# Sparse-attention stage: earlier index-query loads, full-depth two-pass score products, and a reworked softmax and value product

A Trainium2 kernel in Tile, reviewed for correctness before it was run.

## The reference

~~~python
import math
import jax, jax.numpy as jnp
from jax import lax
import numpy as np
D_MODEL = 1024
BATCH = 1
SEQ = 512
DEPTH = 1
MIX_W = 512
ATTN_HEADS = 8
ATTN_HEAD_DIM = 64
IDX_HEADS = 8
IDX_DIM = 64
TOPK_MAX = 256
Q_BLOCK = 128
N_BUCKETS = 32
MAX_DISTANCE = 128
RWKV_HEADS = 8
RWKV_HEAD_DIM = 64
LORA_DECAY = 64
LORA_ICLR = 64
LORA_GATE = 128
CONV_CH = 512
CONV_W = 3
D_FF = 2816
N_BRANCH = 3
NORM_EPS = 1e-6
GN_EPS = 64e-5
NEG_INF = -1e30
ATTN_COLS = 3 * MIX_W + IDX_HEADS * IDX_DIM + IDX_DIM + IDX_HEADS
RWKV_COLS = 3 * MIX_W + LORA_DECAY + LORA_ICLR + LORA_GATE
CONV_COLS = 3 * CONV_CH
GATE_COLS = N_BRANCH * D_MODEL
IN_COLS = ATTN_COLS + RWKV_COLS + CONV_COLS + GATE_COLS
kernel_name = 'hybrid_dsa_rwkv7_shortconv_block'
def split_cols(z, sizes):
    out, start = [], 0
    for n in sizes:
        out.append(z[..., start:start + n])
        start += n
    return out
def rmsnorm(x, g):
    xf = x.astype(jnp.float32)
    y = xf * lax.rsqrt(jnp.mean(xf * xf, axis=-1, keepdims=True) + NORM_EPS)
    return (y * g.astype(jnp.float32)).astype(x.dtype)
def token_shift(z):
    return jnp.pad(z, ((0, 0), (1, 0), (0, 0)))[:, :-1]
def causal_dwconv(z, w):
    s = z.shape[1]
    zp = jnp.pad(z, ((0, 0), (CONV_W - 1, 0), (0, 0)))
    return sum(zp[:, j:j + s] * w[:, j] for j in range(CONV_W))
def t5_bucket(dist):
    n = jnp.maximum(dist, 0)
    max_exact = N_BUCKETS // 2
    nf = jnp.maximum(n, 1).astype(jnp.float32)
    large = max_exact + (jnp.log(nf / max_exact) / math.log(MAX_DISTANCE / max_exact)
                         * (N_BUCKETS - max_exact)).astype(jnp.int32)
    large = jnp.minimum(large, N_BUCKETS - 1)
    return jnp.where(n < max_exact, n, large)
def dsa_attention(z_attn, positions, rel_bias):
    b, s, _ = z_attn.shape
    q, k, v, qi, ki, wi = split_cols(z_attn, (MIX_W, MIX_W, MIX_W, IDX_HEADS * IDX_DIM, IDX_DIM, IDX_HEADS))
    q = q.reshape(b, s, ATTN_HEADS, ATTN_HEAD_DIM)
    k = k.reshape(b, s, ATTN_HEADS, ATTN_HEAD_DIM)
    v = v.reshape(b, s, ATTN_HEADS, ATTN_HEAD_DIM)
    qi = qi.reshape(b, s, IDX_HEADS, IDX_DIM)
    wi = wi * IDX_HEADS ** -0.5
    n_keep = min(TOPK_MAX, s // 4)
    nb = s // Q_BLOCK
    s_idx = jnp.arange(s, dtype=jnp.int32)
    t_blocks = s_idx.reshape(nb, Q_BLOCK)
    gather = jax.vmap(lambda a, i: a[i])
    def to_blocks(a):
        return jnp.moveaxis(a.reshape((b, nb, Q_BLOCK) + a.shape[2:]), 1, 0)
    def one_block(args):
        q_b, qi_b, wi_b, pos_b, t_b = args
        sc = jnp.einsum('bqhd,bsd->bqsh', qi_b, ki) * IDX_DIM ** -0.5
        score = jnp.einsum('bqsh,bqh->bqs', jax.nn.relu(sc), wi_b).astype(jnp.float32)
        score = jnp.where(s_idx[None, None, :] <= t_b[None, :, None], score, NEG_INF)
        _, sel = lax.top_k(score, n_keep)
        k_sel = gather(k, sel)
        v_sel = gather(v, sel)
        logits = jnp.einsum('bqhd,bqkhd->bqhk', q_b, k_sel).astype(jnp.float32) * ATTN_HEAD_DIM ** -0.5
        dist = pos_b[:, :, None] - gather(positions, sel)
        bias = rel_bias[t5_bucket(dist)].astype(jnp.float32)
        logits = logits + jnp.moveaxis(bias, -1, 2)
        valid = (sel <= t_b[None, :, None])[:, :, None, :]
        p = jax.nn.softmax(jnp.where(valid, logits, NEG_INF), axis=-1)
        o = jnp.einsum('bqhk,bqkhd->bqhd', p.astype(v.dtype), v_sel)
        return o.reshape(b, Q_BLOCK, MIX_W)
    out = lax.map(one_block, (to_blocks(q), to_blocks(qi), to_blocks(wi), to_blocks(positions), t_blocks))
    return jnp.moveaxis(out, 0, 1).reshape(b, s, MIX_W)
def rwkv7_mix(z, mu, w0, w_up, a0, a_up, g_up, k_k, k_a, r_k, ln_w, ln_b):
    b, s, _ = z.shape
    f32 = jnp.float32
    z = z + (token_shift(z) - z) * mu
    r, k, v, wd, ad, gd = split_cols(z, (MIX_W, MIX_W, MIX_W, LORA_DECAY, LORA_ICLR, LORA_GATE))
    log_w = -jax.nn.softplus(-(w0 + jnp.tanh(wd) @ w_up).astype(f32)) - 0.5
    decay = jnp.exp(-jnp.exp(log_w))
    a_f = jax.nn.sigmoid((a0 + ad @ a_up).astype(f32))
    g = jax.nn.sigmoid(gd) @ g_up
    heads = lambda t: t.astype(f32).reshape(b, s, RWKV_HEADS, RWKV_HEAD_DIM)
    kk = heads(k * k_k)
    kk = kk / jnp.maximum(jnp.sqrt(jnp.sum(kk * kk, axis=-1, keepdims=True)), 1e-12)
    k_mod = k.astype(f32) * (1 + (a_f - 1) * k_a)
    r_h, w_h, k_h, v_h, a_h = heads(r), heads(decay), heads(k_mod), heads(v), heads(a_f)
    def step(state, inp):
        r_t, w_t, k_t, v_t, ka_t, kb_t = inp
        sa = jnp.einsum('bhij,bhj->bhi', state, ka_t)
        state = state * w_t[:, :, None, :] + sa[..., None] * kb_t[:, :, None, :] + v_t[..., None] * k_t[:, :, None, :]
        return state, jnp.einsum('bhij,bhj->bhi', state, r_t)
    tm = lambda t: jnp.moveaxis(t, 1, 0)
    s0 = jnp.zeros((b, RWKV_HEADS, RWKV_HEAD_DIM, RWKV_HEAD_DIM), f32)
    _, y = lax.scan(step, s0, (tm(r_h), tm(w_h), tm(k_h), tm(v_h), tm(-kk), tm(kk * a_h)))
    y = jnp.moveaxis(y, 0, 1)
    mean = jnp.mean(y, axis=-1, keepdims=True)
    var = jnp.mean(jnp.square(y - mean), axis=-1, keepdims=True)
    hn = (RWKV_HEADS, RWKV_HEAD_DIM)
    y = (y - mean) * lax.rsqrt(var + GN_EPS) * ln_w.astype(f32).reshape(hn) + ln_b.astype(f32).reshape(hn)
    y = y + jnp.sum(r_h * k_h * r_k.astype(f32).reshape(hn), axis=-1, keepdims=True) * v_h
    return (y.reshape(b, s, MIX_W) * g.astype(f32)).astype(z.dtype)
def conv_glu_ffn(h, w_up, conv_w, w_down):
    a, g = jnp.split(h @ w_up, 2, axis=-1)
    return (jax.nn.silu(causal_dwconv(a, conv_w)) * g) @ w_down
def setup_inputs(seed: int = 0) -> dict:
    key = jax.random.key(seed)
    ks = jax.random.split(key, 32)
    nrm = lambda k, shape, scale: jax.random.normal(k, shape, jnp.float32) * scale
    L = DEPTH
    return {
        'x': nrm(ks[0], (BATCH, SEQ, D_MODEL), 1.0),
        'c': nrm(ks[1], (BATCH, D_MODEL), 1.0),
        'positions': jnp.broadcast_to(jnp.arange(SEQ, dtype=jnp.int32), (BATCH, SEQ)),
        'rel_bias': nrm(ks[2], (N_BUCKETS, ATTN_HEADS), 0.5),
        'final_norm': 1.0 + nrm(ks[3], (D_MODEL,), 0.02),
        'ada_w': nrm(ks[4], (L, D_MODEL, 6 * D_MODEL), 0.5 * D_MODEL ** -0.5),
        'ada_b': nrm(ks[5], (L, 6 * D_MODEL), 0.02),
        'norm_mix': 1.0 + nrm(ks[6], (L, D_MODEL), 0.02),
        'w_in': nrm(ks[7], (L, D_MODEL, IN_COLS), D_MODEL ** -0.5),
        'rwkv_mu': jax.random.uniform(ks[8], (L, RWKV_COLS), jnp.float32),
        'rwkv_w0': jax.random.uniform(ks[9], (L, MIX_W), jnp.float32, -4.0, 0.0),
        'rwkv_w_up': nrm(ks[10], (L, LORA_DECAY, MIX_W), 0.1),
        'rwkv_a0': nrm(ks[11], (L, MIX_W), 0.1),
        'rwkv_a_up': nrm(ks[12], (L, LORA_ICLR, MIX_W), LORA_ICLR ** -0.5),
        'rwkv_g_up': nrm(ks[13], (L, LORA_GATE, MIX_W), LORA_GATE ** -0.5),
        'rwkv_k_k': 0.85 + nrm(ks[14], (L, MIX_W), 0.1),
        'rwkv_k_a': 1.0 + nrm(ks[15], (L, MIX_W), 0.1),
        'rwkv_r_k': nrm(ks[16], (L, MIX_W), 0.1),
        'rwkv_ln_w': 1.0 + nrm(ks[17], (L, MIX_W), 0.02),
        'rwkv_ln_b': nrm(ks[18], (L, MIX_W), 0.02),
        'sc_conv_w': nrm(ks[19], (L, CONV_CH, CONV_W), CONV_W ** -0.5),
        'w_branch': nrm(ks[20], (L, N_BRANCH, MIX_W, D_MODEL), MIX_W ** -0.5),
        'w_o': nrm(ks[21], (L, D_MODEL, D_MODEL), D_MODEL ** -0.5),
        'norm_ffn': 1.0 + nrm(ks[22], (L, D_MODEL), 0.02),
        'ffn_w_up': nrm(ks[23], (L, D_MODEL, 2 * D_FF), D_MODEL ** -0.5),
        'ffn_conv_w': nrm(ks[24], (L, D_FF, CONV_W), CONV_W ** -0.5),
        'ffn_w_down': nrm(ks[25], (L, D_FF, D_MODEL), D_FF ** -0.5),
    }
def reference(x, c, positions, rel_bias, final_norm, ada_w, ada_b, norm_mix, w_in,
              rwkv_mu, rwkv_w0, rwkv_w_up, rwkv_a0, rwkv_a_up, rwkv_g_up, rwkv_k_k, rwkv_k_a,
              rwkv_r_k, rwkv_ln_w, rwkv_ln_b, sc_conv_w, w_branch, w_o, norm_ffn,
              ffn_w_up, ffn_conv_w, ffn_w_down):
    b, s, _ = x.shape
    for l in range(DEPTH):
        mod = (c @ ada_w[l] + ada_b[l])[:, None, :]
        sh1, sc1, g1, sh2, sc2, g2 = jnp.split(mod, 6, axis=-1)
        h = rmsnorm(x, norm_mix[l]) * (1 + sc1) + sh1
        z = h @ w_in[l]
        z_attn, z_rwkv, z_conv, z_gate = split_cols(z, (ATTN_COLS, RWKV_COLS, CONV_COLS, GATE_COLS))
        o_attn = dsa_attention(z_attn, positions, rel_bias)
        o_rwkv = rwkv7_mix(z_rwkv, rwkv_mu[l], rwkv_w0[l], rwkv_w_up[l], rwkv_a0[l], rwkv_a_up[l],
                           rwkv_g_up[l], rwkv_k_k[l], rwkv_k_a[l], rwkv_r_k[l], rwkv_ln_w[l], rwkv_ln_b[l])
        c_b, c_c, c_x = split_cols(z_conv, (CONV_CH, CONV_CH, CONV_CH))
        o_conv = c_b * causal_dwconv(c_c * c_x, sc_conv_w[l])
        gates = jax.nn.sigmoid(z_gate).reshape(b, s, N_BRANCH, D_MODEL)
        merged = sum(gates[:, :, i] * (o @ w_branch[l, i]) for i, o in enumerate((o_attn, o_rwkv, o_conv)))
        x = x + g1 * (merged @ w_o[l])
        h = rmsnorm(x, norm_ffn[l]) * (1 + sc2) + sh2
        x = x + g2 * conv_glu_ffn(h, ffn_w_up[l], ffn_conv_w[l], ffn_w_down[l])
    return rmsnorm(x, final_norm)
_drawn_inputs = setup_inputs
def setup_inputs(seed=0):
    import zlib
    import numpy as np
    out = dict(_drawn_inputs(seed))
    spreads = {}
    factors = {'final_norm': 25.762,
     'norm_mix': 3.095,
     'rwkv_a0': 8.0,
     'rwkv_ln_w': 185.285,
     'rwkv_ln_b': 192.723,
     'norm_ffn': 14.762,
     'rel_bias': 6.006,
     'rwkv_w_up': 3.32,
     'rwkv_k_k': 7.395}
    for name, (base, spread) in spreads.items():
        noise = np.random.default_rng([zlib.crc32(name.encode()), seed]).standard_normal(out[name].shape)
        drawn = base * np.exp(spread * noise) if base else spread * noise
        out[name] = __import__('jax').numpy.asarray(drawn.astype(out[name].dtype))
    for name, factor in factors.items():
        out[name] = (out[name] * factor).astype(out[name].dtype)
    return out
~~~

## The kernel before

This version passed the check below.

Parts that the change does not touch are left out, as marked.

~~~python
import math
from contextlib import ExitStack
import numpy as np
import concourse.bass as bass
import concourse.tile as tile
from concourse import mybir
from concourse._compat import with_exitstack
F32 = mybir.dt.float32
F32R = mybir.dt.float32r
BF16 = mybir.dt.bfloat16
F16 = mybir.dt.float16
I32 = mybir.dt.int32
AF = mybir.ActivationFunctionType
ALU = mybir.AluOpType
AX = mybir.AxisListType
D, S, MIX, DFF = 1024, 512, 512, 2816
H, HD = 8, 64
N_BUCKETS, MAX_DISTANCE = 32, 128
N_KEEP = min(256, S // 4)
NORM_EPS, GN_EPS = 1e-6, 64e-5
NEG = -1e30
MARK = -3.0e38
C_ATT = 0
C_RWKV = 3 * MIX + 512 + 64 + 8
C_CONV = C_RWKV + 3 * MIX + 256
C_GATE = C_CONV + 3 * 512
K_AR, K_BO, K_CM, K_THR, K_JM = 0, 128, 256, 384, 385
N_CONST = 389
# ... lines 29 to 49 left out
def hybrid_block(ctx, tc, ins, out, consts, dbg=None, stop=99):
    nc = tc.nc
    PE, ACT, DVE, POOL, SP = nc.tensor, nc.scalar, nc.vector, nc.gpsimd, nc.sync
    sb = ctx.enter_context(tc.tile_pool(name="sb", bufs=1))
    pp = ctx.enter_context(tc.tile_pool(name="pp", bufs=1, space=bass.MemoryType.PSUM))
    def tap(name, ap):
        if dbg is not None and name in dbg:
            SP.dma_start(dbg[name], ap)
    def dram(name, offset, ap):
        t = ins[name]
        return bass.AP(tensor=t.tensor, offset=t.offset + offset, ap=ap)
    def mm_bank():
        return pp.tile([128, 512], F32, name="mm", tag="mm", bufs=3)
    def sd_bank():
        return pp.tile([128, 512], F32, name="sd", tag="sd", bufs=5)
    def T(name, shape, dt=F32, tag=None, bufs=1, pool=None):
        return (pool or sb).tile(shape, dt, name=name, tag=tag or name, bufs=bufs)
    def right_pool(name):
        es = ExitStack()
        es.pool = es.enter_context(tc.tile_pool(name=name, bufs=1, side="right", reuse_waits="tile"))
        return es
    def left_pool(name):
        es = ctx.enter_context(ExitStack())
        es.pool = es.enter_context(tc.tile_pool(name=name, bufs=1, reuse_waits="tile"))
# ... lines 74 to 115 left out
    def load_raw(shape, srcs, own=None):
        if own is None:
            raw = wp.pool.tile(shape, F32, name="wraw", tag="wraw", bufs=n_raw)
        else:
            raw = own[0].tile(shape, F32, name="xraw", tag="xraw", bufs=own[1])
# ... lines 121 to 123 left out
    def weights(name, base, ld, k0, kt, cols, own=None, raw_own=None):
# ... lines 125 to 132 left out
        with tc.high_priority(offset=4000):
            hi = pool.tile([128, kt, wid], F32R, name=tag + "hi", tag=tag + "hi", bufs=bufs)
            ACT.activation(hi, raw, AF.Copy)
            lo = pool.tile([128, kt, wid], F32R, name=tag + "lo", tag=tag + "lo", bufs=bufs)
# ... lines 137 to 248 left out
    pm = sd_bank()
    def h_chunk(step, acc, i):
        for g in range(2):
            o = 8 * g + step
# ... lines 253 to 259 left out
        return DVE.tensor_tensor(hT[1][:, step, :], x_, hT[0][:, step, :], op=ALU.subtract).ins
    def first_columns(step):
        if step < len(first_cols):
            w_first[step] = weights("w_in", 0, C_GATE + 3 * D, 0, 8, [(C_RWKV + first_cols[step] * 128, 128)],
# ... lines 264 to 349 left out
    for i, name in ((18, "rwkv_k_a"), (22, "rwkv_w0"), (26, "rwkv_a0")):
        DVE.tensor_scalar(rcol[:, i:i + 4], cv(name, 0, 4), 0.5, None, op0=ALU.mult)
    def mixed(dst, i):
        ps = z_first.pop(i) if i in z_first else z_col(C_RWKV + i * 128)
        ACT.activation(dst, ps, AF.Copy, scale=rcol[:, i:i + 1])
        DVE.scalar_tensor_tensor(dst[:, 1:], ps[:, :511], cv("rwkv_mu", i), dst[:, 1:], op0=ALU.mult, op1=ALU.add)
    lora_g = T("lora_g", [128, 512], pool=rl.pool)
    E_HALF = math.exp(-0.5)
    rw = right_pool("rw")
    AR = T("AR", [128, 4, 8, 2, 64], pool=rw.pool)
    HYL = T("HYL", [128, 32, 4, 64], pool=rw.pool)
    UV = T("UV", [128, 4, 8, 2, 64], pool=rw.pool)
    MV = T("MV", [128, 4, 8, 64], pool=rw.pool)
    LG = T("LG", [128, 32, 32], pool=rw.pool)
    pc = T("pc", [128, 4, 8], pool=rw.pool)
    blk = tc.dram_tile([2, 128, 32, 32], F32, name="blk")
    halves = [(slice(0, 64), slice(64, 128)), (slice(64, 128), slice(0, 64))]
    chunks = lambda t: t.rearrange("p (c t) -> p c t", t=64)
    ep = right_pool("ep")
    E = lambda name, shape, tag=None, bufs=1: T(name, shape, pool=ep.pool, tag=tag, bufs=bufs)
    up, lora = E("up", [128, 512]), E("lora", [128, 512])
# ... lines 371 to 374 left out
    mixed(lora_g, 13)
    ACT.activation(lora_g, lora_g, AF.Tanh, scale=0.5)
    DVE.tensor_scalar(lora_g, lora_g, 1.0, None, op0=ALU.add)
    keep = ep.pool.tile([128, 512], BF16, name="keep", tag="keep")
    DVE.memset(keep, 1.0)
    DVE.memset(keep[:, 0:512:64], 0.0)
    for p in range(4):
        i = p % 2
        if i == 0:
            a2, c2 = E("a", [128, 2, 512]), E("cs", [128, 2, 512])
            for pp_ in (p, p + 1):
                c = slice(pp_ * 128, (pp_ + 1) * 128)
                ps, ps2 = sd_bank(), sd_bank()
                PE.matmul(ps, up[0:64, c], lora[0:64], start=True, stop=True)
                PE.matmul(ps2, up[64:128, c], lora[64:128], start=True, stop=True)
                ACT.activation(c2[:, pp_ - p], ps, AF.Tanh, scale=0.5, bias=rcol[:, 22 + pp_:23 + pp_])
                DVE.tensor_scalar(c2[:, pp_ - p], c2[:, pp_ - p], 1.0, None, op0=ALU.add)
                ACT.activation(a2[:, pp_ - p], ps2, AF.Tanh, scale=0.5, bias=rcol[:, 26 + pp_:27 + pp_])
        a, cs = a2[:, i], c2[:, i]
        k, r, kn, km, P, iP = (E(n, [128, 512]) for n in ("k", "r", "kn", "km", "P", "iP"))
        DVE.tensor_tensor_scan(cs, keep, cs, 0.0, op0=ALU.mult, op1=ALU.add)
        ACT.activation(P, cs, AF.Exp, scale=-0.5 * E_HALF)
        ACT.activation(iP, cs, AF.Exp, scale=0.5 * E_HALF)
        DVE.tensor_copy(pc[:, p], chunks(P)[:, :, 63])
        mixed(k, 4 + p)
        ACT.activation(kn, k, AF.Square, scale=cv("rwkv_k_k", p))
        ps = sd_bank()
        for tb in range(4):
            PE.matmul(ps[:, 2 * tb:2 * tb + 2], kn[:, tb * 128:(tb + 1) * 128], bones[:, 0:128:64], start=True, stop=True)
        ss = T("kss", [128, 8], pool=rl.pool)
        DVE.tensor_scalar(ss, ps[:, :8], 1e-24, None, op0=ALU.max)
        rsqrt_bits(ss, 8)
        DVE.tensor_copy(km.rearrange("p (g j) -> p g j", j=64), ss.unsqueeze(2).to_broadcast([128, 8, 64]))
        ps = sd_bank()
        for tb in range(4):
            PE.transpose(ps[:, tb * 128:(tb + 1) * 128], km[:, tb * 128:(tb + 1) * 128], ident)
        DVE.scalar_tensor_tensor(kn, k, cv("rwkv_k_k", p), ps, op0=ALU.mult, op1=ALU.mult)
        DVE.tensor_scalar(km, a, rcol[:, 18 + p:19 + p], rcol[:, 14 + p:15 + p], op0=ALU.mult, op1=ALU.add)
        DVE.tensor_tensor(km, km, k, op=ALU.mult)
        A_, R_ = AR[:, p, :, 0, :], AR[:, p, :, 1, :]
# ... lines 415 to 417 left out
        BK = E("BK", [128, 8, 2, 64])
# ... lines 419 to 432 left out
        for w0 in range(0, 9, 4):
            n = min(4, 9 - w0)
            ps = sd_bank()
            for w in range(n):
                PE.transpose(ps[:, w * 128:(w + 1) * 128], vp[:, (w0 + w) * 64:(w0 + w) * 64 + 128], ident)
            v4 = ps.rearrange("p (w h d) -> p w h d", w=4, h=2)
            if w0 < 8:
                ACT.activation(UV[64:128, p, w0:w0 + n, 0, :], v4[64:128, :n, 0, :], AF.Copy)
            lo = 1 if w0 == 0 else 0
            ACT.activation(UV[0:64, p, w0 + lo - 1:w0 + n - 1, 1, :], v4[0:64, lo:n, 1, :], AF.Copy)
        LM = E("LM", [128, 8, 2, 64])
        for c0 in (0, 4):
            for hh in range(2):
# ... lines 446 to 450 left out
                v = ps.rearrange("p (u x t) -> p u x t", u=4, x=2)
                bc = lambda m: m.unsqueeze(1).to_broadcast([128, 4, 64])
                DVE.tensor_tensor(LM[:, c0:c0 + 4, hh, :], v[:, :, 0, :], bc(mask_l), op=ALU.mult)
                DVE.tensor_tensor(HYL[:, p * 8 + c0:p * 8 + c0 + 4, 1 + hh, :], v[:, :, 1, :], bc(mask_n), op=ALU.mult)
# ... lines 455 to 466 left out
        ACT.activation(MV[:, p], chunks(ps), AF.Copy)
        for eng, c in ((DVE, slice(0, 4)), (POOL, slice(4, 8))):
            eng.tensor_tensor(BK[:, c], BK[:, c], pc[:, p, c].unsqueeze(2).unsqueeze(2).to_broadcast([128, 4, 2, 64]), op=ALU.mult)
        for c0 in (0, 4):
            ps = sd_bank()
            for c in range(c0, c0 + 4):
                o = (c - c0) * 128
                PE.transpose(ps[:, o:o + 128], BK[:, c].rearrange("p a b -> p (a b)"), ident)
            ACT.activation(HYL[:, p * 8 + c0:p * 8 + c0 + 4, 0:4:3, :], ps.rearrange("p (u h d) -> p u h d", u=4, h=2), AF.Copy)
    ep.close()
    sp = right_pool("sp")
    X = lambda name, shape, tag=None, bufs=1: T(name, shape, pool=sp.pool, tag=tag, bufs=bufs)
    sub = X("sub", [128, 2, 32, 32])
# ... lines 480 to 484 left out
    for s_ in range(31):
        n, w = 31 - s_, s_ + 1
        t_ = st[:, :n * w].rearrange("p (a b) -> p a b", a=n)
        DVE.tensor_tensor(t_, Ls[:, s_, s_ + 1:].unsqueeze(2).to_broadcast([128, n, w]),
                          Ts[:, s_:s_ + 1, :w].to_broadcast([128, n, w]), op=ALU.mult)
        DVE.tensor_tensor(Ts[:, s_ + 1:, :w], Ts[:, s_ + 1:, :w], t_, op=ALU.add)
    Dm = X("Dm", [128, 32, 32])
# ... lines 492 to 494 left out
    TT = X("TT", [128, 32, 64], tag="sub")
# ... lines 496 to 498 left out
    for rnd in range(2):
        for u0 in (0, 16):
            ps = sd_bank()
            for u in range(u0, u0 + 16):
                for hh in range(2):
                    b = hh * 64
                    o = slice((u - u0) * 32, (u - u0) * 32 + 32)
                    if rnd == 0:
                        PE.matmul(ps[b + 32:b + 64, o], LG[b:b + 32, u, :], Dm[b:b + 32, u, :],
                                  start=True, stop=True, tile_position=(b, b + 32))
                    else:
                        PE.matmul(ps[b:b + 32, o], LG[b + 32:b + 64, u, :], TT[b + 32:b + 64, u, 32:64],
                                  start=True, stop=True, tile_position=(b + 32, b))
            for hh in range(2):
                q = slice(hh * 64 + 32 * (1 - rnd), hh * 64 + 32 * (1 - rnd) + 32)
                src = ps[q].rearrange("p (u s) -> p u s", u=16)
                if rnd == 0:
                    ACT.activation(LG[q, u0:u0 + 16, :], src, AF.Copy)
                else:
                    ACT.activation(TT[q, u0:u0 + 16, 32:64], src, AF.Copy)
    S_ = None
    for c in range(8):
        if c:
# ... lines 522 to 527 left out
            DVE.tensor_tensor(Xs, px[:, :256].rearrange("p (i d) -> p i d", i=4), MV[:, :, c, :], op=ALU.add)
        else:
            Xs = MV[:, :, 0, :]
        pu = sd_bank()
# ... lines 532 to 539 left out
        for p in range(4):
            for hh in range(2):
                o = (p * 2 + hh) * 64
                PE.matmul(ph[:, o:o + 64], HYL[:, p * 8 + c, 2 * hh:2 * hh + 2, :].rearrange("p a b -> p (a b)"),
                          UV[:, p, c, hh, :], start=(o == 0), stop=True, skip_group_check=True)
        ph4 = ph.rearrange("p (i h d) -> p i h d", i=4, h=2)
        if c < 7:
            Sn = X("S", [128, 4, 64], bufs=2)
            if c:
                Sp = X("Sp", [128, 4, 64], bufs=1)
                POOL.tensor_tensor(Sp, S_, pc[:, :, c:c + 1].to_broadcast([128, 4, 64]), op=ALU.mult)
            for hh in range(2):
                q = halves[hh][0]
                if c:
                    DVE.tensor_tensor(Sn[q], ph4[q, :, hh, :], Sp[q], op=ALU.add)
                else:
                    DVE.tensor_copy(Sn[q], ph4[q, :, hh, :])
        if c:
            for p in range(4):
                for hh in range(2):
                    q, z = halves[hh]
                    o = (p * 2 + hh) * 64
                    PE.matmul(ph[z, o:o + 64], AR[q, p, c, 1, :], S_[q, p, :], start=False, stop=True,
                              skip_group_check=True)
        for hh in range(2):
            z = halves[hh][1]
            ACT.activation(MV[z, :, c, :], ph4[z, :, hh, :], AF.Copy)
        if c < 7:
            S_ = Sn
    Y3 = MV.rearrange("p i c d -> p (i c) d")
    sq3 = UV[:, :, :, 0, :].rearrange("p i c d -> p (i c) d")
    gn = X("gn", [128, 2, 32])
    bc = lambda v: v.unsqueeze(2).to_broadcast([128, 32, 64])
    DVE.tensor_reduce(gn[:, 0], Y3, axis=AX.X, op=ALU.add)
    DVE.tensor_scalar(gn[:, 0], gn[:, 0], 1.0 / HD, None, op0=ALU.mult)
    DVE.tensor_tensor(Y3, Y3, bc(gn[:, 0]), op=ALU.subtract)
    ACT.activation(sq3, Y3, AF.Square)
    DVE.tensor_reduce(gn[:, 1], sq3, axis=AX.X, op=ALU.add)
    DVE.tensor_scalar(gn[:, 1], gn[:, 1], 1.0 / HD, GN_EPS, op0=ALU.mult, op1=ALU.add)
    rsqrt_bits(gn[:, 1], 32)
    DVE.tensor_tensor(Y3, Y3, bc(gn[:, 1]), op=ALU.mult)
    for p in range(4):
        ps = sd_bank()
        for c in range(8):
            for hh in range(2):
                q, z = halves[hh]
                PE.matmul(ps[q, c * 64:(c + 1) * 64], MV[z, p, c, :], ident[z, z], start=True, stop=True)
        t = X("yg", [128, 512], tag="st" if p % 2 else "Dm")
        ACT.activation(t, ps, AF.Identity, scale=cv("rwkv_ln_w", p), bias=cv("rwkv_ln_b", p))
        DVE.tensor_tensor(t, t, o_rw[:, p, :], op=ALU.add)
        ps = sd_bank()
        PE.matmul(ps, g_up[:, p * 128:(p + 1) * 128], lora_g, start=True, stop=True)
        DVE.scalar_tensor_tensor(o_rw[:, p, :], t, 0.5, ps, op0=ALU.mult, op1=ALU.mult)
    sp.close()
    rw.close()
    rl.close()
    tap("o_rwkv", o_rw)
    cw = T("cw", [128, 4, 3])
    POOL.dma_start(cw, dram("sc_conv_w", 0, [[3, 128], [384, 4], [1, 3]]))
    cvp = left_pool("cvp")
    o_cv = T("o_cv", [128, 4, 512], pool=cvp.pool)
    def conv3(dst, src, wts):
        ACT.activation(dst, src, AF.Copy, scale=wts[:, 2:3])
        DVE.scalar_tensor_tensor(dst[:, 1:], src[:, :511], wts[:, 1:2], dst[:, 1:], op0=ALU.mult, op1=ALU.add)
        DVE.scalar_tensor_tensor(dst[:, 2:], src[:, :510], wts[:, 0:1], dst[:, 2:], op0=ALU.mult, op1=ALU.add)
    for m in range(4):
        ps_c = z_col(C_CONV + 512 + m * 128)
        cc = wk()
        ACT.activation(cc, ps_c, AF.Copy)
        ps_x = z_col(C_CONV + 1024 + m * 128)
        DVE.tensor_tensor(cc, cc, ps_x, op=ALU.mult)
        cy = wk()
        conv3(cy, cc, cw[:, m, :])
        ps_b = z_col(C_CONV + m * 128)
        DVE.tensor_tensor(o_cv[:, m, :], cy, ps_b, op=ALU.mult)
    tap("o_conv", o_cv)
    adp = left_pool("adp")
    bi = right_pool("bi")
    posq = rel_pos("posq", [128, S], [(lambda t: t, dram("positions", 0, [[0, 128], [1, S]]))], pos0, bi.pool)
    bias_d = tc.dram_tile([4, 128, H, 4, 128], F32, name="bias_d")
    def bias_steps():
        for b in range(4):
            n = S - 128 * b
            stage = {}
            for half in range(2):
                mk = []
                for g in range(16):
                    gg = half * 16 + g
                    m_ = T("mk", [128, 512], F16, tag="mk", bufs=18, pool=bi.pool)
                    DVE.tensor_scalar(m_[:, :n], posq[:, b * 128:], thr[:, b, gg:gg + 1], None, op0=ALU.is_ge)
                    mk.append(m_)
                for qb in range(b, 4):
                    ps = sd_bank()
                    for g in range(16):
                        for i in range(2):
                            PE.matmul(ps[:, g * 32:(g + 1) * 32], mk[g][:, (qb - b) * 128:(qb - b + 1) * 128],
                                      dmat[:, i].rearrange("p j h -> p (j h)"), start=(i == 0), stop=(i == 1))
                    if half == 0:
                        stage[qb] = T("stage", [128, 8, 4, 2, 16], tag="stage", bufs=4, pool=bi.pool)
                    src = ps.rearrange("p (g j h) -> p h j g", g=16, j=4)
                    for hh in range(2):
                        ACT.activation(stage[qb][:, hh * 4:hh * 4 + 4, :, half, :], src[:, hh * 4:hh * 4 + 4], AF.Copy,
                                       scale=pw[:, 0:1])
                    if half == 1:
                        ACT.dma_start(bias_d[qb, :, :, b, :], stage[qb].rearrange("p h j t g -> p h (j t g)"))
                yield
    bias = bias_steps()
    z_att = tc.dram_tile([3, 4, 128, 2, 512], F32, name="z_att")
    z_ki = tc.dram_tile([64, 2, 512], F32, name="z_ki")
    z_wi = tc.dram_tile([8, 512], F32, name="z_wi")
    z_v = tc.dram_tile([4, 128, 512], F32, name="z_v")
    def split_out(dst, ps, scale):
        n = ps.shape[0]
        hi = T("wk", [128, 512], F32R, tag="wk", bufs=4)
        lo = T("wk", [128, 512], F32R, tag="wk", bufs=4)
        ACT.activation(hi[:n], ps, AF.Copy, scale=scale)
        DVE.scalar_tensor_tensor(lo[:n], ps, scale, hi[:n], op0=ALU.mult, op1=ALU.subtract)
        ACT.dma_start(dst[:, 0, :], hi[:n].bitcast(F32))
        SP.dma_start(dst[:, 1, :], lo[:n].bitcast(F32))
    def att_cols(c0, slot, scale):
        for i in range(4):
            if slot == 1:
                next(ada, None)
            if slot < 2:
                next(bias, None)
            split_out(z_att[slot, i], z_col(c0 + i * 128), scale)
    att_cols(C_ATT + 3 * MIX, 2, HD ** -0.5)
    ps = z_col(C_ATT + 4 * MIX, 72)
    split_out(z_ki, ps[0:64], 1.0)
    t = wk()
    ACT.activation(t[64:72], ps[64:72], AF.Copy, scale=H ** -0.5)
    ACT.dma_start(z_wi, t[64:72])
    att_cols(C_ATT, 0, HD ** -0.5)
    att_cols(C_ATT + MIX, 1, 1.0)
    for c in range(0, 512, 256):
        w = [w_in(C_ATT + 2 * MIX + c, 256, k0, 4) for k0 in (0, 4)]
        for t2 in range(2):
            ps = mm_bank()
            for i in range(2):
                for k in range(2):
                    mm_n(ps[:, i * 256:(i + 1) * 256], hT, 2 * t2 + i, w[k], 4 * k, k == 0, k == 1)
            t = wk()
            ACT.activation(t, ps, AF.Copy)
            ACT.dma_start(z_v[2 * t2:2 * t2 + 2, :, c:c + 256].rearrange("b p n -> p b n"),
                          t.rearrange("p (b n) -> p b n", b=2))
    bi.close()
    op_ = left_pool("op")
    def load_q(dst, z, t0, n):
        row = 2 * 512
        for hh in range(2):
            src = bass.AP(tensor=z.tensor, offset=z.offset + hh * 512 + t0, ap=[[row, 64], [64 * row + (1 - 2 * hh) * 512, 2], [1, n]])
            POOL.dma_start(dst[hh * 64:(hh + 1) * 64], src)
    def two_pass(ps, q, hh, q0, k_hi, k_lo, n):
        r = slice(hh * 64, hh * 64 + 64)
        PE.matmul(ps[:, :n], q[:, hh, q0:q0 + 128], k_hi[:, :n], start=True, stop=False)
        PE.matmul(ps[:, :n], q[r, hh, q0:q0 + 128], k_lo[r, :n], start=False, stop=True)
    att = right_pool("att")
    vtok = T("vtok", [128, 4, 512], pool=att.pool)
    sel = {0: cmask}
    for qb in range(1, 4):
        sel[qb] = T("sc", [128, (qb + 1) * 128], tag="sc%d" % qb, pool=att.pool)
    ix = right_pool("ix")
    qi = T("qi", [128, 4, 2, 384], F32R, pool=ix.pool)
    for i in range(4):
        load_q(qi[:, i], z_att[2, i], 128, 384)
    ki = T("ki", [128, 2, 512], F32R, pool=ix.pool)
    for hh in range(2):
        POOL.dma_start(ki[hh * 64:(hh + 1) * 64], z_ki)
    wiT = T("wiT", [8, 512], pool=ix.pool)
    SP.dma_start(wiT, z_wi)
    SP.dma_start(vtok, z_v.rearrange("b p n -> p b n"))
    wi = T("wi", [128, 4, 8], pool=ix.pool)
    ps = sd_bank()
    for tb in range(4):
        PE.transpose(ps[:, tb * 8:tb * 8 + 8], wiT[:, tb * 128:(tb + 1) * 128], ident[0:8, 0:8])
    DVE.tensor_copy(wi, ps[:, :32].rearrange("p (t h) -> p t h", h=8))
    for qb in range(1, 4):
        n = (qb + 1) * 128
        sc = sel[qb]
        for h in range(H):
            ps = sd_bank()
            two_pass(ps, qi[:, h // 2], h % 2, (qb - 1) * 128, ki[:, 0], ki[:, 1], n)
            rl_ = T("rl_", [128, 512], tag="rl_", bufs=2, pool=ix.pool)
            ACT.activation(rl_[:, :n], ps[:, :n], AF.Relu)
            if h == 0:
                DVE.tensor_scalar(sc, rl_[:, :n], wi[:, qb, h:h + 1], None, op0=ALU.mult)
            else:
                DVE.scalar_tensor_tensor(sc, rl_[:, :n], wi[:, qb, h:h + 1], sc, op0=ALU.mult, op1=ALU.add)
        POOL.affine_select(out=sc[:, qb * 128:], in_=sc[:, qb * 128:], pattern=[[-1, 128]], compare_op=ALU.is_ge,
                           fill=NEG, base=0, channel_multiplier=1)
        m8 = T("m8", [128, 8], tag="m8", bufs=2, pool=ix.pool)
        for _ in range(N_KEEP // 8):
            DVE.max(m8, sc)
            DVE.match_replace(sc, m8, sc, MARK)
        DVE.tensor_scalar(sc, sc, MARK, NEG, op0=ALU.not_equal, op1=ALU.mult)
        tap("selm%d" % qb, sc)
    ix.close()
    def o_pair():
        o = T("o", [128, 2, 4, 512], F32R, tag="o", pool=op_.pool)
        return o[:, 0], o[:, 1]
    o_at = T("o_at", [128, 4, 512], pool=op_.pool)
    sm = right_pool("sm")
    M = lambda name, shape, dt=F32, bufs=2: T(name, shape, dt, bufs=bufs, pool=sm.pool)
    for pr in range(4):
        q = M("qs", [128, 2, 512], F32R)
        load_q(q, z_att[0, pr], 0, 512)
        kh, kl = M("kh", [128, 2, 512], F32R), M("kl", [128, 512], F32R)
        for hh in range(2):
            POOL.dma_start(kh[hh * 64:(hh + 1) * 64], z_att[1, pr, :, 0, :].rearrange("(h r) t -> r h t", h=2))
        POOL.dma_start(kl, z_att[1, pr, :, 1, :])
        pT = M("pT", [128, 4, 640], bufs=1)
        for qb in range(4):
            n = (qb + 1) * 128
            bt = M("bt", [128, 2, 512])
            SP.dma_start(bt[:, :, :n], bias_d[qb, :, 2 * pr:2 * pr + 2, :qb + 1, :].rearrange("p h b s -> p h (b s)"))
            POOL.tensor_tensor(bt[:, :, :n], bt[:, :, :n], sel[qb].unsqueeze(1).to_broadcast([128, 2, n]), op=ALU.add)
            rs = M("rs", [128, 3, 2])
            lg = []
            for hh in range(2):
                ps = sd_bank()
                two_pass(ps, q, hh, qb * 128, kh[:, hh], kl, max(n, 256))
                lg.append(M("lg", [128, 512], bufs=3))
                DVE.tensor_tensor_reduce(lg[hh][:, :n], ps[:, :n], bt[:, hh, :n], 1.0, -3.0e38, op0=ALU.add, op1=ALU.max,
                                         accum_out=rs[:, 0, hh:hh + 1])
            DVE.tensor_scalar(rs[:, 1], rs[:, 0], -1.0, None, op0=ALU.mult)
            for hh in range(2):
                ACT.activation(lg[hh][:, :n], lg[hh][:, :n], AF.Exp, bias=rs[:, 1, hh:hh + 1], accum_out=rs[:, 2, hh:hh + 1])
            DVE.reciprocal(rs[:, 0], rs[:, 2])
            for hh in range(2):
                DVE.tensor_scalar(lg[hh][:, :n], lg[hh][:, :n], rs[:, 0, hh:hh + 1], None, op0=ALU.mult)
                pt = sd_bank()
                for b in range(qb + 1):
                    j = (b, qb - b)[hh]
                    PE.transpose(pt[:, j * 128:(j + 1) * 128], lg[hh][:, b * 128:(b + 1) * 128], ident)
                flat = pT.rearrange("p r q -> p (r q)")
                o, step = ((qb + 1) * 128, 640) if hh == 0 else ((3 - qb) * 640, 768)
                dst = bass.AP(tensor=flat.tensor, offset=flat.offset + o, ap=[list(flat.ap[0]), [step, qb + 1], [1, 128]])
                ACT.activation(dst, pt[:, :n].rearrange("p (b q) -> p b q", q=128), AF.Copy)
        po = sd_bank()
        for b in range(4):
            for hh in range(2):
                h = 2 * pr + hh
                PE.matmul(po[hh * 64:(hh + 1) * 64, b * 128:], vtok[:, b, h * 64:(h + 1) * 64],
                          pT[:, b, (b + 1) * 128:] if hh == 0 else pT[:, 3 - b, :(4 - b) * 128],
                          start=(b == 0), stop=(b == 3), skip_group_check=True)
        ACT.activation(o_at[:, pr, :], po, AF.Copy)
    sm.close()
    att.close()
    tap("o_attn", o_at)
    mg = left_pool("mg")
    merged = T("merged", [128, 8, 512], pool=mg.pool)
    fin = right_pool("fin")
    wo = right_pool("wo")
    wo_pair = lambda: tuple(T("mg_" + n, [128, 8, 512], F32R, pool=wo.pool) for n in ("hi", "lo"))
    mg_hl = wo_pair()
    def branch(i, o, first, last):
        for m2 in range(4):
            gate = []
            for m in range(2):
                ps = z_col(C_GATE + i * D + (m2 * 2 + m) * 128)
                sg = wk()
                if first:
                    ACT.activation(sg, ps, AF.Sigmoid)
                else:
                    ACT.activation(sg, ps, AF.Tanh, scale=0.5)
                for _ in range(4):
                    next(ada, None)
                gate.append(sg)
            for m in range(2):
                mm = m2 * 2 + m
                w = weights("w_branch", i * MIX * D, D, 0, 4, [(mm * 128, 128)])
                ps = mm_bank()
                mm_t(ps, w, o)
                dst = merged[:, mm, :]
                if first:
                    ACT.activation(dst, ps, AF.Copy, scale=2.0)
                    POOL.tensor_tensor(dst, dst, gate[m], op=ALU.mult)
                    continue
                DVE.scalar_tensor_tensor(gate[m], gate[m], 1.0, ps, op0=ALU.add, op1=ALU.mult)
                DVE.tensor_tensor(dst, dst, gate[m], op=ALU.add)
                if last:
                    ACT.activation(mg_hl[0][:, mm, :], dst, AF.Copy, scale=0.5)
                    DVE.scalar_tensor_tensor(mg_hl[1][:, mm, :], dst, 0.5, mg_hl[0][:, mm, :], op0=ALU.mult, op1=ALU.subtract)
    def split_o(src):
        o = o_pair()
        for c in range(4):
            ACT.activation(o[0][:, c, :], src[:, c, :], AF.Copy)
            DVE.tensor_tensor(o[1][:, c, :], src[:, c, :], o[0][:, c, :], op=ALU.subtract)
        return o
    branch(1, split_o(o_rw), True, False)
    branch(2, split_o(o_cv), False, False)
    lo_engine[0] = DVE
    branch(0, split_o(o_at), False, True)
    tap("merged", merged)
    mg.close()
# ... lines 835 to 839 left out
    tw = left_pool("tw")
    xw = right_pool("xw")
    ht = right_pool("ht")
    urgent = lambda: tc.high_priority(offset=9000)
    def row_bc(c0, pool):
        row = T("row%d" % c0, [128, D], pool=pool)
        for hf in range(2):
            ps = sd_bank()
            for c in range(4):
                PE.transpose(ps[:, c * 128:(c + 1) * 128], modc[:, c0 + hf * 4 + c:c0 + hf * 4 + c + 1].to_broadcast([128, 128]),
                             ident)
            ACT.activation(row[:, hf * 512:hf * 512 + 512], ps, AF.Copy)
        return row
    x1 = [T("x1", [128, D], bufs=4, pool=xw.pool) for _ in range(4)]
    for tb in range(4):
# ... lines 855 to 860 left out
    POOL.dma_start(fw, dram("ffn_conv_w", 0, [[3, 128], [384, 22], [1, 3]]))
    def residual(x, hf, bank, row, ss):
        c = slice(hf * 512, hf * 512 + 512)
        t = wk()
        with urgent():
            DVE.tensor_tensor(t, bank, row[:, c], op=ALU.mult)
            DVE.tensor_tensor(x[:, c], x[:, c], t, op=ALU.add)
            ACT.activation(t, x[:, c], AF.Square, accum_out=ss[:, hf:hf + 1])
    def rstd_tb(ss, tb):
        v = ss[:, 0:1]
# ... lines 871 to 873 left out
    N2 = 256
    k1, k2, t1, t2 = slice(0, 4), slice(4, 8), slice(0, N2), slice(N2, 512)
    h2 = T("h_hi", [128, 8, 512], F32R), T("h_lo", [128, 8, 512], F32R)
    blk_h = lambda r, t: tuple(h[:, r, t] for h in h2)
    cut = lambda w, r: tuple(x[:, r] for x in w)
    ws = ("s", 3)
    def pair(shape, src, ring=None):
        pool, tag, bufs = (wp.pool, "w", 3) if ring is None else (fs.pool,) + ring
        with tc.high_priority(offset=4000):
            hi, lo = (T(tag + n, shape, F32R, bufs=bufs, pool=pool) for n in ("hi", "lo"))
            ACT.activation(hi, src, AF.Copy)
            DVE.tensor_tensor(lo, src, hi, op=ALU.subtract)
        return hi, lo
    up, raw_a, raw_22 = {}, {}, {}
# ... lines 888 to 892 left out
    def up_s(m):
# ... lines 894 to 896 left out
        s12, s34 = T("fS", [128, 8, 128], pool=fs.pool), ra
        with tc.high_priority(offset=4000):
            POOL.tensor_tensor(s12[:, 0:4], a21, a22, op=ALU.add)
            POOL.tensor_tensor(s12[:, 4:8], s12[:, 0:4], a11, op=ALU.subtract)
# ... lines 901 to 906 left out
    def product(ps, w, b, first):
        for k in range(4):
            PE.matmul(ps, w[0][:, k], b[0][:, k], start=first and k == 0, stop=False, skip_group_check=True)
            PE.matmul(ps, w[0][:, k], b[1][:, k], start=False, stop=False, skip_group_check=True)
            PE.matmul(ps, w[1][:, k], b[0][:, k], start=False, stop=k == 3, skip_group_check=True)
    xbank, snap = {}, {}
    sn = lambda name: T(name, [128, N2], bufs=2 if name != "p1" else 4, pool=fs.pool)
    ahead = 2
    def x_first(m):
# ... lines 916 to 920 left out
    def x_second(m):
        product(xbank[m][:, :N2], up[m][2], b_of[2], False)
    def h_block(c, th, dst):
        ps = sd_bank()
        with urgent():
            for i in range(2):
                PE.transpose(ps[:, i * 128:(i + 1) * 128], xn[2 * th + i][:, c * 128:(c + 1) * 128], ident)
            ACT.activation(dst, ps[:, :N2], AF.Identity, scale=modc[:, 32 + c:33 + c], bias=modc[:, 24 + c:25 + c])
    def split_to(dst, c, src):
        with urgent():
            ACT.activation(dst[0][:, c], src, AF.Copy)
            DVE.tensor_tensor(dst[1][:, c], src, dst[0][:, c], op=ALU.subtract)
    banks = [mm_bank() for _ in range(3)] + [sd_bank() for _ in range(5)]
    def w_o(k0, hf, ring=None):
        raw = load_raw([128, 2, 512], [((lambda r: r), dram("w_o", k0 * 128 * D + hf * 512, [[D, 128], [128 * D, 2], [1, 512]]))])
        return pair([128, 2, 512], raw, ring)
    for k0 in (0, 2):
        for hf in range(2):
            w = w_o(k0, hf)
            for tb in range(4):
                mm_n(banks[tb * 2 + hf], mg_hl, tb, w, k0, k0 == 0, False)
    tail = {(k0, hf): w_o(k0, hf, ws if k0 + hf > 4 else None) for k0 in (4, 6) for hf in range(2)}
    plain = 2
    strs = [m for m in range(plain, 21) if (m - plain) % 3 < 2]
    w_plain = {(m, p): pair([128, 8, 128], up_raw(p * DFF + m * 128), ws if m == 1 else None) for m in range(plain) for p in range(2)}
    ss = T("ss2", [128, 4, 2], pool=fin.pool)
    x1_d = tc.dram_tile([4, 128, D], F32, name="x1_d")
# ... lines 948 to 950 left out
    for tb in range(4):
        for hf in range(2):
            for k0 in (4, 6):
                mm_n(banks[tb * 2 + hf], mg_hl, tb, tail[k0, hf], k0, False, k0 == 6)
            residual(x1[tb], hf, banks[tb * 2 + hf], g1, ss[:, tb])
        ACT.dma_start(x1_d[tb], x1[tb])
        tap("x1_%d" % tb, x1[tb])
        xn[tb] = T("xn", [128, D], pool=xw.pool) if tb == 3 else x1[tb]
        rstd = rstd_tb(ss[:, tb], tb)
        with urgent():
# ... lines 961 to 965 left out
    tq = wo_pair()
    for i, j in enumerate((5, 6, 7, 4)):
        b_of[j] = tuple(h.rearrange("p (i c) (x t) -> p i c x t", i=4, x=2)[:, i].rearrange("p c x t -> p (c x) t") for h in tq)
    p_plain = {k: (sd_bank() if k[0] == 1 else mm_bank()) for k in w_plain}
    def plain_half(t):
        for k in w_plain:
# ... lines 972 to 998 left out
    tw.close()
    ff = right_pool("ff")
    f = T("f", [128, 22, 512], pool=ff.pool)
    def plain_end(m, pa, pg):
# ... lines 1003 to 1009 left out
    last = None
    for n, m in enumerate(strs):
        m1, m2 = ([*strs, None, None][n + i] for i in (1, 2))
        if m2:
# ... lines 1014 to 1016 left out
        if m + 1 not in strs and m < 21:
            w_next = [pair([128, 8, 128], up_raw(p * DFF + (m + 1) * 128)) for p in range(2)]
        else:
            w_next = None
        w, p1 = up[m], snap.pop(m)
# ... lines 1022 to 1075 left out
    def w_down(m):
# ... lines 1077 to 1079 left out
        return pair([128, D], raw, ws if ring else None)
    def down(tb, hf, u, m, w, first=False, last=False):
        ps, c = banks[tb * 2 + hf], slice(hf * 512, hf * 512 + 512)
        hi, lo = (f_cols(x, m, tb) for x in u)
# ... lines 1084 to 1128 left out
_INS = ['x', 'c', 'positions', 'rel_bias', 'final_norm', 'ada_w', 'ada_b', 'norm_mix', 'w_in',
# ... lines 1130 to 1132 left out
def kernel(**inputs):
# ... lines 1134 to 1138 left out
    for name in _INS:
        a = np.ascontiguousarray(inputs[name])
        arrays["in_" + name] = a
        aps[name] = nc.dram_tensor("in_" + name, a.shape, mybir.dt.from_np(a.dtype), kind="ExternalInput").ap()
    k = shape_constants()
    arrays["shape_consts"] = k
    consts = nc.dram_tensor("shape_consts", k.shape, F32, kind="ExternalInput").ap()
    out = nc.dram_tensor("out_dram", (1, S, D), F32, kind="ExternalOutput").ap()
# ... lines 1147 to 1151 left out
~~~

## The change

The change opens the attention and indexer pools before the bias pool, so the indexer operands can be fetched while the remaining attention columns are projected. It runs both score passes over all 128 contraction rows, which also adds the low-by-low term. The softmax takes a running minimum of the negated logits as its bias. The value product is formed token-major from unnormalised weights, scaled by the reciprocal sum, and transposed once per block into `o_at`.

~~~diff
--- before.py
+++ after.py
@@ -613,8 +613,10 @@
         ps_b = z_col(C_CONV + m * 128)
         DVE.tensor_tensor(o_cv[:, m, :], cy, ps_b, op=ALU.mult)
     tap("o_conv", o_cv)
     adp = left_pool("adp")
+    att = right_pool("att")
+    ix = right_pool("ix")
     bi = right_pool("bi")
     posq = rel_pos("posq", [128, S], [(lambda t: t, dram("positions", 0, [[0, 128], [1, S]]))], pos0, bi.pool)
     bias_d = tc.dram_tile([4, 128, H, 4, 128], F32, name="bias_d")
     def bias_steps():
@@ -624,9 +626,9 @@
             for half in range(2):
                 mk = []
                 for g in range(16):
                     gg = half * 16 + g
-                    m_ = T("mk", [128, 512], F16, tag="mk", bufs=18, pool=bi.pool)
+                    m_ = T("mk", [128, 512], F16, tag="mk", bufs=16, pool=bi.pool)
                     DVE.tensor_scalar(m_[:, :n], posq[:, b * 128:], thr[:, b, gg:gg + 1], None, op0=ALU.is_ge)
                     mk.append(m_)
                 for qb in range(b, 4):
                     ps = sd_bank()
@@ -662,14 +664,31 @@
                 next(ada, None)
             if slot < 2:
                 next(bias, None)
             split_out(z_att[slot, i], z_col(c0 + i * 128), scale)
+    def load_q(dst, z, t0, n):
+        row = 2 * 512
+        for hh in range(2):
+            src = bass.AP(tensor=z.tensor, offset=z.offset + hh * 512 + t0, ap=[[row, 64], [64 * row + (1 - 2 * hh) * 512, 2], [1, n]])
+            POOL.dma_start(dst[hh * 64:(hh + 1) * 64], src)
     att_cols(C_ATT + 3 * MIX, 2, HD ** -0.5)
     ps = z_col(C_ATT + 4 * MIX, 72)
     split_out(z_ki, ps[0:64], 1.0)
     t = wk()
     ACT.activation(t[64:72], ps[64:72], AF.Copy, scale=H ** -0.5)
     ACT.dma_start(z_wi, t[64:72])
+    vtok = T("vtok", [128, 4, 512], pool=att.pool)
+    sel = {0: cmask}
+    for qb in range(1, 4):
+        sel[qb] = T("sc", [128, (qb + 1) * 128], tag="sc%d" % qb, pool=att.pool)
+    qi = T("qi", [128, 4, 2, 384], F32R, pool=ix.pool)
+    for i in range(4):
+        load_q(qi[:, i], z_att[2, i], 128, 384)
+    ki = T("ki", [128, 2, 512], F32R, pool=ix.pool)
+    for hh in range(2):
+        POOL.dma_start(ki[hh * 64:(hh + 1) * 64], z_ki)
+    wiT = T("wiT", [8, 512], pool=ix.pool)
+    POOL.dma_start(wiT, z_wi)
     att_cols(C_ATT, 0, HD ** -0.5)
     att_cols(C_ATT + MIX, 1, 1.0)
     for c in range(0, 512, 256):
         w = [w_in(C_ATT + 2 * MIX + c, 256, k0, 4) for k0 in (0, 4)]
@@ -683,31 +702,11 @@
             ACT.dma_start(z_v[2 * t2:2 * t2 + 2, :, c:c + 256].rearrange("b p n -> p b n"),
                           t.rearrange("p (b n) -> p b n", b=2))
     bi.close()
     op_ = left_pool("op")
-    def load_q(dst, z, t0, n):
-        row = 2 * 512
-        for hh in range(2):
-            src = bass.AP(tensor=z.tensor, offset=z.offset + hh * 512 + t0, ap=[[row, 64], [64 * row + (1 - 2 * hh) * 512, 2], [1, n]])
-            POOL.dma_start(dst[hh * 64:(hh + 1) * 64], src)
     def two_pass(ps, q, hh, q0, k_hi, k_lo, n):
-        r = slice(hh * 64, hh * 64 + 64)
         PE.matmul(ps[:, :n], q[:, hh, q0:q0 + 128], k_hi[:, :n], start=True, stop=False)
-        PE.matmul(ps[:, :n], q[r, hh, q0:q0 + 128], k_lo[r, :n], start=False, stop=True)
-    att = right_pool("att")
-    vtok = T("vtok", [128, 4, 512], pool=att.pool)
-    sel = {0: cmask}
-    for qb in range(1, 4):
-        sel[qb] = T("sc", [128, (qb + 1) * 128], tag="sc%d" % qb, pool=att.pool)
-    ix = right_pool("ix")
-    qi = T("qi", [128, 4, 2, 384], F32R, pool=ix.pool)
-    for i in range(4):
-        load_q(qi[:, i], z_att[2, i], 128, 384)
-    ki = T("ki", [128, 2, 512], F32R, pool=ix.pool)
-    for hh in range(2):
-        POOL.dma_start(ki[hh * 64:(hh + 1) * 64], z_ki)
-    wiT = T("wiT", [8, 512], pool=ix.pool)
-    SP.dma_start(wiT, z_wi)
+        PE.matmul(ps[:, :n], q[:, hh, q0:q0 + 128], k_lo[:, :n], start=False, stop=True)
     SP.dma_start(vtok, z_v.rearrange("b p n -> p b n"))
     wi = T("wi", [128, 4, 8], pool=ix.pool)
     ps = sd_bank()
     for tb in range(4):
@@ -742,13 +741,13 @@
     M = lambda name, shape, dt=F32, bufs=2: T(name, shape, dt, bufs=bufs, pool=sm.pool)
     for pr in range(4):
         q = M("qs", [128, 2, 512], F32R)
         load_q(q, z_att[0, pr], 0, 512)
-        kh, kl = M("kh", [128, 2, 512], F32R), M("kl", [128, 512], F32R)
-        for hh in range(2):
-            POOL.dma_start(kh[hh * 64:(hh + 1) * 64], z_att[1, pr, :, 0, :].rearrange("(h r) t -> r h t", h=2))
-        POOL.dma_start(kl, z_att[1, pr, :, 1, :])
-        pT = M("pT", [128, 4, 640], bufs=1)
+        kh, kl = M("kh", [128, 2, 512], F32R), M("kl", [128, 2, 512], F32R)
+        for i, k in enumerate((kh, kl)):
+            for hh in range(2):
+                POOL.dma_start(k[hh * 64:(hh + 1) * 64], z_att[1, pr, :, i, :].rearrange("(h r) t -> r h t", h=2))
+        o_tok = M("o_tok", [128, 4, 128], bufs=1)
         for qb in range(4):
             n = (qb + 1) * 128
             bt = M("bt", [128, 2, 512])
             SP.dma_start(bt[:, :, :n], bias_d[qb, :, 2 * pr:2 * pr + 2, :qb + 1, :].rearrange("p h b s -> p h (b s)"))
@@ -756,33 +755,31 @@
             rs = M("rs", [128, 3, 2])
             lg = []
             for hh in range(2):
                 ps = sd_bank()
-                two_pass(ps, q, hh, qb * 128, kh[:, hh], kl, max(n, 256))
+                two_pass(ps, q, hh, qb * 128, kh[:, hh], kl[:, hh], max(n, 256))
                 lg.append(M("lg", [128, 512], bufs=3))
-                DVE.tensor_tensor_reduce(lg[hh][:, :n], ps[:, :n], bt[:, hh, :n], 1.0, -3.0e38, op0=ALU.add, op1=ALU.max,
+                DVE.tensor_tensor_reduce(lg[hh][:, :n], ps[:, :n], bt[:, hh, :n], -1.0, 3.0e38, op0=ALU.add, op1=ALU.min,
                                          accum_out=rs[:, 0, hh:hh + 1])
-            DVE.tensor_scalar(rs[:, 1], rs[:, 0], -1.0, None, op0=ALU.mult)
+                ACT.activation(lg[hh][:, :n], lg[hh][:, :n], AF.Exp, bias=rs[:, 0, hh:hh + 1], scale=-1.0,
+                               accum_out=rs[:, 1, hh:hh + 1])
+            DVE.reciprocal(rs[:, 2], rs[:, 1])
+            po = sd_bank()
             for hh in range(2):
-                ACT.activation(lg[hh][:, :n], lg[hh][:, :n], AF.Exp, bias=rs[:, 1, hh:hh + 1], accum_out=rs[:, 2, hh:hh + 1])
-            DVE.reciprocal(rs[:, 0], rs[:, 2])
-            for hh in range(2):
-                DVE.tensor_scalar(lg[hh][:, :n], lg[hh][:, :n], rs[:, 0, hh:hh + 1], None, op0=ALU.mult)
                 pt = sd_bank()
                 for b in range(qb + 1):
-                    j = (b, qb - b)[hh]
-                    PE.transpose(pt[:, j * 128:(j + 1) * 128], lg[hh][:, b * 128:(b + 1) * 128], ident)
-                flat = pT.rearrange("p r q -> p (r q)")
-                o, step = ((qb + 1) * 128, 640) if hh == 0 else ((3 - qb) * 640, 768)
-                dst = bass.AP(tensor=flat.tensor, offset=flat.offset + o, ap=[list(flat.ap[0]), [step, qb + 1], [1, 128]])
-                ACT.activation(dst, pt[:, :n].rearrange("p (b q) -> p b q", q=128), AF.Copy)
+                    PE.transpose(pt[:, b * 128:(b + 1) * 128], lg[hh][:, b * 128:(b + 1) * 128], ident)
+                pT = M("pT", [128, 512])
+                ACT.activation(pT[:, :n], pt[:, :n], AF.Copy)
+                h = 2 * pr + hh
+                for b in range(qb + 1):
+                    PE.matmul(po[:, hh * 64:(hh + 1) * 64], pT[:, b * 128:(b + 1) * 128], vtok[:, b, h * 64:(h + 1) * 64],
+                              start=(b == 0), stop=(b == qb))
+            DVE.tensor_tensor(o_tok[:, qb].rearrange("p (h d) -> p h d", h=2), po[:, :128].rearrange("p (h d) -> p h d", h=2),
+                              rs[:, 2].unsqueeze(2).to_broadcast([128, 2, 64]), op=ALU.mult)
         po = sd_bank()
-        for b in range(4):
-            for hh in range(2):
-                h = 2 * pr + hh
-                PE.matmul(po[hh * 64:(hh + 1) * 64, b * 128:], vtok[:, b, h * 64:(h + 1) * 64],
-                          pT[:, b, (b + 1) * 128:] if hh == 0 else pT[:, 3 - b, :(4 - b) * 128],
-                          start=(b == 0), stop=(b == 3), skip_group_check=True)
+        for qb in range(4):
+            PE.transpose(po[:, qb * 128:(qb + 1) * 128], o_tok[:, qb], ident)
         ACT.activation(o_at[:, pr, :], po, AF.Copy)
     sm.close()
     att.close()
     tap("o_attn", o_at)
~~~

## The check

The check is the build for the chip, then a run in the instruction-level simulator with its race detector on. The run must end, and the outputs must be finite and agree with the reference within bounds. The ways it can end:

A. it passes
B. a data race: two accesses to the same memory (SBUF, PSUM or DRAM) that nothing orders, a PSUM bank conflict among them
C. a semaphore race: a wait that different increments can meet, or an increment or clear that is not ordered with a wait and can change what the wait sees
D. deadlock or hang: instructions wait on each other for ever, whether the build finds the cycle, the simulator stops, or the run times out
E. NaN or inf turns up in an output or on the way
F. wrong values: finite, but they differ from the reference by more than the check allows
G. a read of memory that was never written or still holds another tile's data, or an access out of bounds
H. the build refuses the kernel: no space, an operand or instruction that the hardware rules do not allow, or a check of the builder such as low-precision accumulation
I. the chip stops the program with an error

## The review, before the run

**Sign trick in the softmax (least trusted).** `tensor_tensor_reduce(..., -1.0, 3.0e38, op0=ALU.add, op1=ALU.min)` must scale before it reduces.
- If it does, `lg` is -(score+bias) and `rs[:, 0]` is -max. `Exp` with `scale=-1.0` and that bias then gives exp(logit-max).
- Masked entries become +1e30, which is below the 3.0e38 seed, and exponentiate to 0. Each row keeps at least one unmasked key, so the sum is at least about 1.
- If the reduction saw unscaled values, the minimum would be -1e30, every exponential 0, and the reciprocal infinite.
- The old call used scale 1.0 and cannot distinguish the two readings. However, the scaled output is likely the natural input of the reduction.

**Score layouts.** `load_q` puts head 0's high part in rows 0–63 and low part in rows 64–127 of `q[:, 0]`. For `q[:, 1]` the halves are swapped.
- A 128-row product therefore needs the key part duplicated on both halves.
- `kl` is now `[128, 2, 512]` and is loaded like `kh`, with `i` selecting the part. `kl[:, hh]` holds head hh's low part twice.
- `ki` was already duplicated, with `ki[:, 1]` as the low part.
- The sum is (qh+ql)(kh+kl), more exact than before. The F32-to-F32R loads stay on POOL, which the Trainium skill's page "DMA: Bandwidth & Descriptors" requires for casts.

**PSUM groups in `po`.** Head 0 uses columns 0–63 and head 1 uses 64–127 of one bank, each with `start=(b == 0)`.
- The page "PSUM — Partial Sum Buffer" says a start clears bits over the whole bank but keeps data.
- Head 0's group is earlier in code order. Its matmuls become ready with `pT` of head 0, before head 1's transposes and copy.
- The unchanged bias code runs 16 two-matmul groups per bank in this way.

**Bank count.** The first writes in a block are two score banks, `pt`, `po`, `pt`. `po` waits only for one more `pt`, and five `sd` slots are available. The final `po` per pair is written after every block's banks can drain. There is no cycle.

**Slots.** `lg` has 3 slots for 2 per block, `pT` 2, `rs` 2, and `o_tok` 1 per pair. `mk` drops to 16, exactly the 16 live masks of one half. The next half waits for the previous half's matmuls, which need nothing from the next half. Eight `next(bias)` calls match the eight yields.

**Value product.** `pT` is keys × queries and stationary; `vtok` is keys × 64 and moving. The output is queries × 64.
- The scale is `rs[:, 2]` broadcast to `[128, 2, 64]`, with one PSUM input.
- Transposing `o_tok[:, qb]` yields (head, d) rows × 128 queries, the layout `o_at[:, pr, :]` had before.
- `rs[:, 1]` is fully written by both `accum_out`s before `reciprocal`.

**Early loads.** All four `z_att[2]` tiles, `z_ki` and `z_wi` are written before the new POOL loads in code order. These are DRAM tiles with tracked dependencies, and the same access pattern through `z.tensor` was already used. Later writes touch `z_att[0]` and `z_att[1]`. `vtok` is still loaded after `z_v`.

**Pools.** Closing order is `bi`, `ix`, `sm`, `att`, which is last-in first-out. Growing a lower pool under an open one has precedent: `kss` is created in `rl.pool` with `ep` open.

**Space.**
- `att` is about 12.5 KiB, `ix` 22 KiB, and `bi` 34 KiB plus any scratch in `rel_pos`. With `cvp` at 8 KiB this is about 77 KiB above the common tiles.
- The merge phase already holds `cvp` 8, `op` 24, `mg` 16 and `wo` 32, about 80 KiB.
- The `sm` pool is unchanged in total: `kl` gains 4 KiB, while `pT` goes from 10 to 4 KiB and `o_tok` adds 2 KiB. It reaches about 88 KiB with `op`, `att` and `cvp`.
- The fit looks safe, though the left-out allocations keep a small doubt.

**Names.** `load_q` and `sel` are defined before use. Rebinding `i`, `k` and `h` reaches no closure shown.

Chances: A 86, B 2, C 1, D 2, E 2, F 3, G 1, H 3, I 0.

Forecast: A

## The result

The version passed the check. It also gave the right result on a Trainium2 chip.

## Which parts matter

Each of these was run through the same check:

- the change without its part at lines 628 to 628 (from `m_ = T("mk", [128, 512], F16, tag="mk", bufs=18, pool=bi.pool)`) of the kernel before: passed the check
- the change without its part at lines 687 to 709 (from `def load_q(dst, z, t0, n):`) of the kernel before: was refused by the build ("FailWithoutRetryException: tile pool 'att' is still open when its TileContext ends; release it before the context ends (for a tc.tile(), call free() on the tile) /   line 1164, in kernel: with _tile.TileContext(nc) as tc:")
- the change without its part at lines 746 to 784 (from `kh, kl = M("kh", [128, 2, 512], F32R), M("kl", [128, 512], F32R)`) of the kernel before: passed the check

## Why

The score products, the softmax sign and the value accumulation carry most of the risk.

**Softmax sign.** `DVE.tensor_tensor_reduce(... -1.0, 3.0e38, op0=ALU.add, op1=ALU.min, ...)` must scale before it reduces. Then `lg` holds -(score+bias), `rs[:, 0]` holds -max, and `Exp` with `scale=-1.0` gives exp(logit-max). A masked key becomes 1e30, below the 3.0e38 seed, and exponentiates to 0. The version before used scale 1.0 and could not tell the two orders apart; the pass of the full version does. With an unscaled reduction, any row holding a masked key would get a bias near -1e30, a sum of 0 and an infinite reciprocal. Keeping the old seed -3.0e38 with `ALU.min` would have fixed the minimum at the seed, with the same end (not run).

**Two heads in one PSUM bank.** Before, the heads wrote partitions 0–63 and 64–127 of `po`, in different quadrants, so `b` could be the outer loop. Now both write all 128 partitions, in columns 0–63 and 64–127. Each head's `start=(b == 0)` clears the written bits, not the data, of the whole bank. This is safe because all trips of `b` for head 0 precede head 1 in the code, and Tile keeps accesses to one bank of a tile in order. With `b` outside `hh` and these flags, head 1's start would fall after head 0's first product. Head 0's second product would then overwrite its partial sum, giving finite wrong values for `qb >= 1`, unless a check refused the interleaved groups first, since the new calls drop `skip_group_check=True` (not run).

**Score layouts.** `load_q` puts head 0's high rows at 0–63 and its low rows at 64–127 of `q[:, 0]`; `q[:, 1]` has the halves swapped. A product over all 128 rows therefore needs each head's key part on both halves. `ki` already had that, and `kl` is now `[128, 2, 512]`, loaded like `kh`.

The run without the part from line 746 keeps the new `two_pass` but the old `kl` of `[128, 512]`, along with the old softmax and value product. There, head 0's low query rows meet head 1's low key rows, and the reverse for head 1. It passed, so a wrong low-by-low term is too small for the check to see. For that term the new layout's correctness rests on the code.

**Pools.** `att`, `ix` and `bi` open in that order and `bi` closes first; after `ix.close()`, `sm` opens and closes above `att`. Without the part from line 687 the old `right_pool("att")` runs a second time and rebinds the name. The first pool is never closed, and the build refuses: "tile pool 'att' is still open when its TileContext ends". The early opening and the removal belong together.

**Mask slots.** One half makes 16 `mk` tiles, all read for every `qb`, and `bufs=16` covers them. The run with 18 also passed, so neither space nor progress needed the smaller count. With 15, the sixteenth mask would wait for `mk[0]`, whose last reader for `b = 0` follows, in code order, matmuls that need the sixteenth. Only reordering by the scheduler could free it (not run).

**Early loads.** The new POOL loads stand after the writes of `z_att[2]`, `z_ki` and `z_wi`. Later writes of `z_att` go to `z_att[0]` and `z_att[1]`, and `vtok` still loads after `z_v`. The race detector reported nothing.

**Score banks.** First writes run two `ps`, `pt`, `po`, `pt`, five in all against five `sd` slots. `po` is created before the first `pt` but takes its slot later.

The runs do not settle how much space remains beyond the 2 KiB of two masks, nor what the change does to run time.

## On a chip

This version also gave the right result on a Trainium2 chip, so the pass carried over here. In general a simulator pass depends on its model of the written bits: the Trainium skill's page "PSUM — Partial Sum Buffer" says that a start which clears another group's bits gives wrong numbers on the chip and no error. Chip speed and run-to-run variation are not shown.

## The review in hindsight

The forecast was right. The deciding step was working the negated softmax through both possible orders of scale and reduction, and noting that the old call with scale 1.0 "cannot distinguish the two readings". The choice between them was taken only as likely, and the pass bears it out. The layout check of `kl[:, hh]` against `load_q` was also correct, and the counts of banks, masks and yields hold.

One closure was thin. For `po` the review said that head 0's matmuls "become ready with `pT` of head 0, before head 1's transposes and copy". Readiness is not an order. The tracked order of accesses to one bank of a tile, together with `hh` standing outside `b`, is what closes it. The review's precedent, the 16 groups per bank in the bias code, did support the conclusion. It did not point out that the heads had moved from separate quadrants into the same ones, which is why the loop order now matters.

On space it kept a small doubt. The run with 18 masks shows at least 2 KiB to spare while `bi` is open.

## What to carry to other kernels

When two accumulation groups move from different partition quadrants of a bank into the same ones, recheck the loop order and every start flag, since a start clears the written bits of the whole bank in the quadrants it writes. When a reduction is negated, change the seed, the operator and the later scale together, and follow a masked entry through to the reciprocal. A pass does not vouch for a correction term below the check's bounds: here a run that paired low parts of different heads also passed, so such a layout must be read from the code.
